# A change to a kernel

A Trainium2 kernel in raw Bass. Each change is traced through the code before it is run; then its result is given, and at the end why.

## The inputs

From the reference program:

~~~python
D_MODEL = 1024
BATCH = 1
SEQ = 256
DEPTH = 2
HEAD_DIM = 64
BRANCH_DIM = 512
CONV_CH = BRANCH_DIM
CONV_K = 3
ATT_HEADS = BRANCH_DIM // HEAD_DIM
ATT_DIM = ATT_HEADS * HEAD_DIM
RWKV_HEADS = BRANCH_DIM // HEAD_DIM
RWKV_DIM = RWKV_HEADS * HEAD_DIM
DECAY_LORA = 64
AAA_LORA = 64
GATE_LORA = 128
N_BRANCH = 3
MIX_DIM = CONV_CH + ATT_DIM + RWKV_DIM
MOBA_BLOCK = 256
MOBA_TOPK = 3
MOBA_Q_CHUNK = 32
ROPE_THETA = 10000.0
D_FF = 2816
N_EXPERTS = 8
EXPERT_TOPK = 2
MOE_ROWS = 256
LN_EPS = 1e-5
GN_EPS = 64e-5
DN_ALPHA = (2 * DEPTH) ** 0.25
DN_BETA = (8 * DEPTH) ** -0.25
N_DENSE = (DEPTH + 1) // 2
N_MOE = DEPTH // 2
IN_SPLITS = [CONV_CH] * 3 + [ATT_DIM] * 3 + [RWKV_DIM] * 3 + [DECAY_LORA, AAA_LORA, GATE_LORA] + [D_MODEL] * N_BRANCH
P_TOTAL = sum(IN_SPLITS)
SHIFT_DIM = 3 * RWKV_DIM + DECAY_LORA + AAA_LORA + GATE_LORA
kernel_name = "hybrid_conv_moba_rwkv7_deepnorm_moe"
_drawn_inputs = setup_inputs
def setup_inputs(seed: int = 0) -> dict:
    key = jax.random.key(seed)
    ks = jax.random.split(key, 32)
    n = lambda i, shape, s: jax.random.normal(ks[i], shape, jnp.float32) * s
    L = DEPTH
    return {
        "x": n(0, (BATCH, SEQ, D_MODEL), 1.0),
        "w_in": n(1, (L, D_MODEL, P_TOTAL), D_MODEL ** -0.5),
        "conv_w": n(2, (L, CONV_K, CONV_CH), CONV_K ** -0.5),
        "shift_mu": jax.random.uniform(ks[3], (L, SHIFT_DIM), jnp.float32),
        "decay_w0": jax.random.uniform(ks[4], (L, RWKV_DIM), jnp.float32, -4.0, 0.5),
        "decay_w2": n(5, (L, DECAY_LORA, RWKV_DIM), 0.1 * DECAY_LORA ** -0.5),
        "aaa_a0": n(6, (L, RWKV_DIM), 0.1),
        "aaa_w2": n(7, (L, AAA_LORA, RWKV_DIM), AAA_LORA ** -0.5),
        "gate_w2": n(8, (L, GATE_LORA, RWKV_DIM), GATE_LORA ** -0.5),
        "k_k": 1.0 + n(9, (L, RWKV_DIM), 0.1),
        "k_a": 1.0 + n(10, (L, RWKV_DIM), 0.1),
        "r_k": n(11, (L, RWKV_HEADS, HEAD_DIM), 0.1),
        "gn_g": 1.0 + n(12, (L, RWKV_DIM), 0.1),
        "gn_b": n(13, (L, RWKV_DIM), 0.02),
        "w_branch": n(14, (L, MIX_DIM, D_MODEL), BRANCH_DIM ** -0.5),
        "w_out": n(15, (L, D_MODEL, D_MODEL), D_MODEL ** -0.5 * DN_BETA),
        "ln1_g": 1.0 + n(16, (L, D_MODEL), 0.1),
        "ln1_b": n(17, (L, D_MODEL), 0.02),
        "ln2_g": 1.0 + n(18, (L, D_MODEL), 0.1),
        "ln2_b": n(19, (L, D_MODEL), 0.02),
        "ffn_w_gate": n(20, (N_DENSE, D_MODEL, D_FF), D_MODEL ** -0.5),
        "ffn_w_up": n(21, (N_DENSE, D_MODEL, D_FF), D_MODEL ** -0.5),
        "ffn_w_down": n(22, (N_DENSE, D_FF, D_MODEL), D_FF ** -0.5 * DN_BETA),
        "router_w": n(23, (N_MOE, D_MODEL, N_EXPERTS), D_MODEL ** -0.5),
        "moe_w_gate": n(24, (N_MOE, N_EXPERTS, D_MODEL, D_FF), D_MODEL ** -0.5),
        "moe_w_up": n(25, (N_MOE, N_EXPERTS, D_MODEL, D_FF), D_MODEL ** -0.5),
        "moe_w_down": n(26, (N_MOE, N_EXPERTS, D_FF, D_MODEL), D_FF ** -0.5 * DN_BETA),
    }
def setup_inputs(seed=0):
    import zlib
    import numpy as np
    out = dict(_drawn_inputs(seed))
    spreads = {}
    factors = {'decay_w2': 8.0, 'aaa_a0': 5.771, 'k_k': 8.0, 'k_a': 2.775, 'gn_g': 3.312, 'gn_b': 8.0}
    for name, (base, spread) in spreads.items():
        noise = np.random.default_rng([zlib.crc32(name.encode()), seed]).standard_normal(out[name].shape)
        drawn = base * np.exp(spread * noise) if base else spread * noise
        out[name] = __import__('jax').numpy.asarray(drawn.astype(out[name].dtype))
    for name, factor in factors.items():
        out[name] = (out[name] * factor).astype(out[name].dtype)
    return out
~~~

## The kernel

This version passes the check below. Parts that the changes do not touch are left out, as marked.

~~~python
import math
from contextlib import ExitStack
import numpy as np
import concourse.bass as bass
from concourse import mybir
F32 = mybir.dt.float32
F32R = mybir.dt.float32r
I32 = mybir.dt.int32
U32 = mybir.dt.uint32
ALU = mybir.AluOpType
ACT = mybir.ActivationFunctionType
AX = mybir.AxisListType
P = 128
T = 256
D = 1024
KD = D // P
NT = T // P
# ... lines 18 to 20 left out
BT = BR // P
DFF = 2816
NPAIR = DFF // (2 * P)
NE = 8
# ... lines 25 to 27 left out
UN = 2048
# ... lines 29 to 41 left out
SEGMENTS = (("rkv", 3072, 7, 7), ("conv", 0, 6, 6), ("gate0", 4864, 4, 4), ("branch0", 0, 2, 4),
# ... lines 43 to 46 left out
MIX_UNITS = sum(s[2] for s in SEGMENTS)
MIX_JOBS = sum(s[3] for s in SEGMENTS)
FFN_UNITS = 3 * NPAIR
MOE_U0 = 2 * MIX_UNITS + FFN_UNITS
DVE_U0 = MOE_U0 - 1
END_U = MOE_U0 + NE * FFN_UNITS
def layer_unit(l):
    return l * (MIX_UNITS + FFN_UNITS)
# ... lines 55 to 67 left out
def trunk(nc, x, x_t, w_in, w_branch, w_out, w2, gate_w2, par, const, const_att, const_moe, ln_gb,
          router, ffn_gate, ffn_up, ffn_down, moe_gate, moe_up, moe_down, out):
    ctx = ExitStack()
    with ctx:
# ... lines 72 to 79 left out
        w_hi = [sb(f"w_hi{i}", [P, UN], F32R) for i in range(3)]
        w_lo = [sb(f"w_lo{i}", [P, UN], F32R) for i in range(3)]
        x_hi = sb("x_hi", [P, KD, T], F32R)
        x_lo = sb("x_lo", [P, KD, T], F32R)
        o_hi = sb("o_hi", [P, BT, T], F32R)
        o_lo = sb("o_lo", [P, BT, T], F32R)
        xtok_at = place["at"]
        merged = sb("merged", [P, KD, T])
        xtok = sb_at("xtok", [P, NT, D], xtok_at)
# ... lines 89 to 122 left out
        sil = sb("sil", [P, 2, NT, P])
        hid = sb("hid", [P, 2, NT, P])
        sel = sb("sel", [P, NT, P])
        selg = sb("selg", [P, NT, P])
        selgt = sb("selgt", [P, T])
# ... lines 128 to 132 left out
        posm = sb("posm", [P, NT, NE])
        gsel = sb("gsel", [P, NT, NE])
        assert place["at"] <= sc_at
        gb = sb_at("gb", [P, 2, D], sc_at)
        W = [nc.alloc_psum_tensor(f"W{i}", [P, 512], F32) for i in range(3)]
        Y = [nc.alloc_psum_tensor(f"Y{i}", [P, 512], F32) for i in range(4)]
        E = nc.alloc_psum_tensor("E", [P, 512], F32)
# ... lines 140 to 144 left out
        def tiles(ap, n=2):
            return ap.rearrange("p (m t) -> p m t", m=n)
# ... lines 147 to 150 left out
        S = {}
        def sem(name):
            if name not in S:
                S[name] = ctx.enter_context(nc.semaphore(name))
            return S[name]
# ... lines 156 to 158 left out
        w_used = sem("w_used")
# ... lines 160 to 177 left out
        def _(sp):
            def load(u, i, first, second):
                if u >= 3:
# ... lines 181 to 183 left out
                    sp.wait_ge(hi_done, split)
                    sp.wait_ge(lo_pool, split)
                    if u - 3 >= DVE_U0:
                        sp.wait_ge(lo_dve, split_dve)
                sp.dma_start(*first).then_inc(raw_full[u % 3], 16)
                sp.dma_start(*second).then_inc(raw_full[u % 3], 16)
            def load_cols(u, i, w, col):
                d = raw[u % 3][:].rearrange("p (k c) -> p k c", k=KD)
                s = w[:, bass.ds(col, 256)].rearrange("(k p) c -> p k c", p=P)
                load(u, i, (d[:, 0:4, :], s[:, 0:4, :]), (d[:, 4:8, :], s[:, 4:8, :]))
            def load_gate_up(u, i, wg, wu, row, col):
                d = raw[u % 3][:].rearrange("p (k c) -> p k c", k=KD)
                g, v = (w[bass.ds(row, D), bass.ds(col, P)].rearrange("(k p) c -> p k c", p=P) for w in (wg, wu))
                load(u, i, (d[:, :, 0:P], g), (d[:, :, P:2 * P], v))
            def load_rows(u, i, w, row, n=2):
                d = raw[u % 3][:].rearrange("p (k c) -> p k c", k=n)
# ... lines 200 to 206 stand in the diff
                    load_rows(u + 4, i + j - 1, wd, row_hid + 256 * j - 256)
                load_rows(u + 2, i + NPAIR - 1, wd, row_hid + 256 * (NPAIR - 1))
            sp.dma_start(xf[:], x_t).then_inc(sem("x_full"), 16)
            sp.dma_start(cst[:], const).then_inc(sem("cst_full"), 16)
            sp.dma_start(prm[:], par).then_inc(sem("prm_full"), 16)
            for l in range(L):
                for kind, where, n, _ in SEGMENTS:
                    u = layer_unit(l) + UNIT0[kind]
# ... lines 215 to 220 left out
                    elif n % 3 == 0 and u >= 3:
                        with sp.Fori(0, n // 3) as i:
# ... lines 223 to 225 left out
                        for q in range(n):
                            load_cols(u + q, 0, w_in[l], where + 256 * q)
                u = layer_unit(l) + MIX_UNITS
# ... lines 229 to 243 stand in the diff
                expert_loads(END_U)
            sp.wait_ge(sem("out_ready"), 1)
            sp.dma_start(out.rearrange("(n p) d -> p n d", p=P), xtok[:]).then_inc(sem("out_stored"), 16)
            sp.wait_ge(sem("out_stored"), 16)
        @block.tensor
        def _(pe):
            def mm3(out_ap, lhs, rhs, start, stop):
                nc.tensor.matmul(out_ap, lhs[0], rhs[1], start=start, stop=False)
                nc.tensor.matmul(out_ap, lhs[1], rhs[0], start=False, stop=False)
                return nc.tensor.matmul(out_ap, lhs[0], rhs[0], start=False, stop=stop)
            def unit_ready(u, i=0):
                pe.wait_ge(lo_pool, u + 1 + 3 * i)
                if u >= DVE_U0:
                    pe.wait_ge(lo_dve, u + 1 - DVE_U0 + 3 * i)
# ... lines 258 to 261 left out
            def proj_unit(u, j, i=0):
                unit_ready(u, i)
                bank = job_bank(j, i)
                wh, wl = (w[u % 3][:].rearrange("p (k c) -> p k c", k=KD) for w in (w_hi, w_lo))
# ... lines 266 to 270 left out
                last.then_inc(w_used, 1)
            def branch_unit(l, b, u, j):
# ... lines 273 to 275 left out
                wh, wl = (w[u % 3][:].rearrange("p (k c) -> p k c", k=BT) for w in (w_hi, w_lo))
                for h in range(2):
                    bank = job_bank(j + h)
# ... lines 279 to 283 left out
                    last.then_inc(w_used if h else sem("half_done"), 1)
            def out_unit(l, q, u):
# ... lines 286 to 289 left out
                wh, wl = (w[u % 3][:].rearrange("p (k c) -> p k c", k=2) for w in (w_hi, w_lo))
                for k in range(2):
                    kk = 2 * q + k
                    for t in range(NT):
                        tk = slice(t * P, (t + 1) * P)
# ... lines 295 to 299 left out
            def units(l, kind, a, b):
                u0, j0 = layer_unit(l) + UNIT0[kind], l * MIX_JOBS + JOB0[kind]
                if kind == "rkv" and a == 0 and l == 0:
                    pe.wait_ge(sem("x_hi_ready"), 1)
                    pe.wait_ge(sem("x_lo_ready"), 1)
                if kind == "out":
                    for q in range(a, b):
                        out_unit(l, q, u0 + q).then_inc(w_used, 1)
# ... lines 308 to 320 left out
            def transpose(out_ap, in_ap):
                return nc.tensor.transpose(out_ap, in_ap, ident)
# ... lines 323 to 349 left out
            def scores(l, p):
# ... lines 351 to 353 left out
                for u in range(8):
                    c, h = divmod(u, 4)
                    bank = Y[(1 + u) % 4]
# ... lines 357 to 369 left out
            def level(l, p, v):
                n = 2 * l + p
                at = 2 * (LEVELS - 1) * n + 2 * (v - 1)
                for c in range(NT):
                    pe.wait_ge(sem("x_ready"), at + c + 1)
# ... lines 375 to 431 left out
            def attention(l):
# ... lines 433 to 442 left out
                for h in range(8):
                    bank = tiles(Y[(2 + h) % 4][:], 4)
# ... lines 445 to 458 left out
                for h in range(8):
                    pe.wait_ge(sem("pt_ready"), 8 * l + h + 1)
                    o = tiles((E if h < 4 else Y[3])[:])[(h % 2) * HD:(h % 2 + 1) * HD, (h // 2) % 2, :]
                    hc = slice(h * HD, (h + 1) * HD)
                    nc.tensor.matmul(o, vatt[:, 0, hc], pr[:, h, 0:2, :].rearrange("p a b -> p (a b)"), start=True, stop=False)
                    last = nc.tensor.matmul(o[:, P:T], vatt[:, 1, hc], pr[:, h, 2, :], start=False, stop=True)
                last.then_inc(sem("att_done"), 1)
            def norm_transposes(m):
                pe.wait_ge(sem("xn_ready"), m + 1)
                for k in range(KD):
                    for t in range(NT):
# ... lines 470 to 537 stand in the diff
            for l in range(L):
                for name, *args in TIMELINE:
                    if name in handlers:
# ... lines 541 to 547 stand in the diff
            pe.wait_ge(sem("x_lo_ready"), 13)
            for t in range(NT):
                for k in range(KD):
                    last = nc.tensor.matmul(E[:, t * NE:(t + 1) * NE], xf[:, k, t * P:(t + 1) * P], rt_s[:, k, :],
                                            start=k == 0, stop=k == KD - 1)
# ... lines 553 to 555 left out
            nc.tensor.matmul(E[:, 32:40], strict, m0, start=True, stop=True)
            nc.tensor.matmul(E[:, 40:48], ones, m0, start=True, stop=False)
            nc.tensor.matmul(E[:, 40:48], strict, m1, start=False, stop=True)
            nc.tensor.matmul(E[:, 48:56], ones, m0, start=True, stop=False)
            nc.tensor.matmul(E[:, 48:56], ones, m1, start=False, stop=True).then_inc(sem("place_done"), 1)
# ... lines 561 to 564 left out
        def _(act):
            link = chained(act, "act_chain")
            A = nc.scalar.activation
            def split_hi(u, i=0):
                act.wait_ge(raw_full[u % 3], UD * (u // 3 + 1 + i))
                if u >= 3:
                    act.wait_ge(w_used, u - 2 + 3 * i)
                A(w_hi[u % 3][:], raw[u % 3][:], ACT.Copy).then_inc(hi_done, 1)
            def out_of_bank(kind, q, u, j, i=0):
                act.wait_ge(w_used, u + 1 + 3 * i)
# ... lines 575 to 577 left out
                A(dst, tiles(W[j % 3][:]), func).then_inc(bank_free[j % 3], 1)
# ... lines 579 to 600 left out
            def shift(l):
                act.wait_ge(sem("shift_ready"), l + 1)
                link(A(rkvl[0:64, 12, :], rkvl[0:64, 12, :], ACT.Tanh))
                A(rkvl[:, 13, :], rkvl[:, 13, :], ACT.Sigmoid).then_inc(sem("lora_in_ready"), 1)
            def lora(l, p):
# ... lines 606 to 616 left out
                A(t3[:], t2[:], ACT.Exp, scale=KAPPA).then_inc(sem("act_t3"), 1)
                act.wait_ge(sem("act_t3"), n + 1)
                A(t2[:], t2[:], ACT.Exp, scale=-KAPPA)
                A(small[:, 4:6], small[:, 4:6], ACT.Exp, scale=-KAPPA).then_inc(sem("exp_ready"), 1)
            def norm(l, p):
                n = 2 * l + p
                act.wait_ge(sem("ss_done"), n + 1)
                A(td[:].rearrange("p m t -> p (m t)"), Y[2][:], ACT.Sqrt).then_inc(sem("knorm_ready"), 1)
            def prep(l, p):
# ... lines 626 to 628 left out
                A(bktok[:].rearrange("p c v -> p (c v)"), Y[0][:], ACT.Copy).then_inc(sem("tok_ready"), 1)
            def copy_x(n, v):
                at = 2 * (LEVELS - 1) * n + 2 * v
                for c in range(NT):
                    act.wait_ge(sem("x_done"), at + c + 1)
                    A(xm[:, 4 * c:4 * c + 4, :], tiles(Y[c][:], 4), ACT.Copy).then_inc(sem("x_ready"), 1)
            def scores(l, p):
                copy_x(2 * l + p, 0)
            def level(l, p, v):
                n = 2 * l + p
                at = 2 * (LEVELS - 1) * n + 2 * (v - 1)
                for c in range(NT):
                    act.wait_ge(sem("mx_done"), at + c + 1)
                    A(mt[:, 4 * c:4 * c + 4, :], tiles(Y[c][:], 4), ACT.Copy).then_inc(sem("mx_ready"), 1)
# ... lines 643 to 655 left out
            def attention(l):
# ... lines 657 to 667 left out
                for h in range(8):
                    act.wait_ge(sem("pt_done"), 8 * l + h + 1)
                    A(pr[:, h, :, :].rearrange("p s q -> p (s q)"), Y[h % 3][:, 0:3 * P], ACT.Copy).then_inc(sem("pt_ready"), 1)
                act.wait_ge(sem("att_done"), l + 1)
                act.wait_ge(w_used, layer_unit(l) + UNIT0["branch0"] + 2)
                A(o_hi[:, 0:2, :], tiles(E[:]), ACT.Copy)
                A(o_hi[:, 2:4, :], tiles(Y[3][:]), ACT.Copy).then_inc(sem("o_hi_ready"), 1)
                act.wait_ge(sem("o_lo_ready"), 3 * l + 2)
                act.dma_start(gb[:], ln_gb[2 * l]).then_inc(sem("gb_full"), 16)
            def osplit(l, b):
# ... lines 678 to 682 left out
                act.wait_ge(w_used, layer_unit(l) + (UNIT0["branch1"] + 2 if b else 0))
                A(o_hi[:], src[:, 0:BT, :], ACT.Copy).then_inc(sem("o_hi_ready"), 1)
            def msplit(l):
                act.wait_ge(sem("gated"), 8 * (l + 1))
                A(x_hi[:], merged[:], ACT.Copy).then_inc(sem("mhi_ready"), 1)
# ... lines 688 to 691 left out
                act.dma_start(xtok[:], (spill if l else x).rearrange("(n p) d -> p n d", p=P)).then_inc(sem("xres_full"), 16)
# ... lines 693 to 695 left out
            def ln_scale(m):
                act.wait_ge(sem("ln_var_ready"), m + 1)
                A(small[:, 50:52], tiles(small[:, 80:84])[:, :, 1], ACT.Sqrt, bias=small[:, 9:10]).then_inc(sem("ln_sd_ready"), 1)
            def ln_split(m):
# ... lines 700 to 742 stand in the diff
            act.wait_ge(sem("prm_full"), 16)
            act.wait_ge(sem("x_full"), 16)
            A(x_hi[:], xf[:], ACT.Copy).then_inc(sem("x_hi_ready"), 1)
            split_hi(0)
            split_hi(1)
            handlers = {"units": units, "shift": shift, "lora": lora, "norm": norm, "prep": prep, "scores": scores,
                        "level": level, "finish": finish, "attention": attention, "osplit": osplit, "msplit": msplit}
            for l in range(L):
                for name, *args in TIMELINE:
                    if name in handlers:
                        handlers[name](l, *args)
                ln_scale(2 * l)
                ln_split(2 * l)
# ... lines 756 to 762 stand in the diff
                    act.dma_start(spill.rearrange("(n p) d -> p n d", p=P), xtok[:]).then_inc(sem("spilled"), 16)
            act.wait_ge(sem("logits_done"), 1)
            act.wait_ge(sem("top_ready"), 1)
            for t in range(NT):
                last = A(route[:, t, 16:17], route[:, t, 17:18], ACT.Exp)
# ... lines 768 to 777 stand in the diff
            link = chained(pool, "pool_chain")
            def split_lo(u, i=0):
                pool.wait_ge(hi_done, u + 1 + 3 * i)
                c = slice(UN - POOL_MOE if u >= DVE_U0 else 0, UN)
                nc.gpsimd.tensor_tensor(w_lo[u % 3][:, c], raw[u % 3][:, c], w_hi[u % 3][:, c].bitcast(F32), ALU.subtract)\
                    .then_inc(lo_pool, 1)
            def units(l, kind, a, b):
                u0, q = layer_unit(l) + UNIT0[kind], a
                if (b - a) // 3 >= 2:
                    with pool.Fori(0, (b - a) // 3) as i:
# ... lines 788 to 790 left out
                for q in range(q, b):
                    split_lo(u0 + q + 2)
# ... lines 793 to 795 left out
            def scale_xtok(m):
                pool.wait_ge(sem("gb_full"), 16 * (m + 1))
                pool.wait_ge(sem("xnt_done"), 4 * (m + 1))
                for s, op in ((0, ALU.mult), (1, ALU.add)):
                    for t in range(NT):
                        last = nc.gpsimd.tensor_tensor(xtok[:, t, :], xtok[:, t, :], gb[:, s, :], op)
# ... lines 802 to 817 stand in the diff
            nc.gpsimd.memset(small[:, 9:10], LN_EPS).then_inc(sem("eps_ready"), 1)
            nc.gpsimd.memset(ar[:], 0.0).then_inc(sem("ar_zero"), 1)
            split_lo(0)
            split_lo(1)
            for l in range(L):
                for name, *args in TIMELINE:
                    if name == "units":
                        units(l, *args)
                    elif name == "attention":
# ... lines 827 to 838 stand in the diff
            V = nc.vector
            def mark(ins, name, value):
                ins.then_inc(sem(name), 1)
                dve.wait_ge(sem(name), value)
            def split_lo(u, i=0):
                dve.wait_ge(hi_done, u + 1 + 3 * i)
                c = slice(0, UN - POOL_MOE)
                V.tensor_tensor(w_lo[u % 3][:, c], raw[u % 3][:, c], w_hi[u % 3][:, c].bitcast(F32), ALU.subtract)\
                    .then_inc(lo_dve, 1)
            def units(l, kind, a, b):
                u0, j0 = layer_unit(l) + UNIT0[kind], l * MIX_JOBS + JOB0[kind]
# ... lines 850 to 854 left out
            def gate_unit(l, b, q, u, j):
# ... lines 856 to 859 left out
                for h in range(2):
                    if h == 0:
                        dve.wait_ge(sem("half_done"), 2 * (3 * l + b) + q + 1)
                    else:
                        dve.wait_ge(w_used, u + 1)
# ... lines 865 to 867 left out
                    V.tensor_tensor(dst, tiles(W[(j + h) % 3][:]), sgate[:, ft, :], ALU.mult).then_inc(free, 1)
# ... lines 869 to 1036 left out
            def msplit(l):
                dve.wait_ge(sem("mhi_ready"), l + 1)
                V.tensor_tensor(x_lo[:], merged[:], x_hi[:].bitcast(F32), ALU.subtract).then_inc(sem("mlo_ready"), 1)
            def layer_norm(m, added):
                for t in range(NT):
                    for h in range(2):
                        part = xtok[:, t, h * 512:(h + 1) * 512]
# ... lines 1044 to 1054 left out
                for t in range(NT):
                    last = V.tensor_scalar(xtok[:, t, :], xtok[:, t, :], small[:, 80 + 2 * t:81 + 2 * t],
                                           small[:, 54 + t:55 + t], ALU.subtract, ALU.mult)
                mark(last, "xn_ready", m + 1)
            def feature_major(m, l, which):
                for k in range(4):
                    dve.wait_ge(sem("xnt_done"), 4 * m + k + 1)
                    for kk in (2 * k, 2 * k + 1):
                        last = V.tensor_scalar(xf[:, kk, :], tiles(Y[k][:])[:, kk % 2, :], par_col(l, f"ln{which}_g", kk),
                                               par_col(l, f"ln{which}_b", kk), ALU.mult, ALU.add)
                    mark(last, "xf_ready", 4 * m + k + 1)
                for k in range(4):
                    dve.wait_ge(sem("x_hi_ready"), 4 * m + k + 2)
# ... lines 1068 to 1100 stand in the diff
                for t in range(NT):
                    r = route[:, t, :]
                    link(V.tensor_copy(r[:, 0:8], E[:, t * NE:(t + 1) * NE]))
                    link(V.max(r[:, 8:16], r[:, 0:8]))
                    link(V.max_index(idx[:, t, :], r[:, 8:16], r[:, 0:8]))
                    link(V.tensor_copy(r[:, 18:20], idx[:, t, 0:2]))
                    last = V.tensor_tensor(r[:, 17:18], r[:, 9:10], r[:, 8:9], ALU.subtract)
                mark(last, "top_ready", 1)
                dve.wait_ge(sem("gexp_ready"), 1)
                for t in range(NT):
# ... lines 1111 to 1114 left out
                    link(V.tensor_scalar(r[:, 24:32], i8, r[:, 18:19], None, ALU.is_equal))
                    link(V.tensor_scalar(r[:, 32:40], i8, r[:, 19:20], r[:, 22:23], ALU.is_equal, ALU.mult))
                    link(V.scalar_tensor_tensor(gsel[:, t, :], r[:, 24:32], r[:, 21:22], r[:, 32:40], ALU.mult, ALU.add))
                    last = V.scalar_tensor_tensor(r[:, 40:48], i8, r[:, 19:20], r[:, 24:32], ALU.is_equal, ALU.add)
                mark(last, "mask_ready", 1)
                dve.wait_ge(sem("place_done"), 1)
                for t in range(NT):
                    r = route[:, t, :]
                    link(V.scalar_tensor_tensor(r[:, 48:56], E[:, 32 + 8 * t:40 + 8 * t], 1.0, r[:, 40:48], ALU.add, ALU.mult))
# ... lines 1124 to 1148 stand in the diff
                        "scores": scores, "level": level, "chain": chain, "finish": finish, "attention": attention,
                        "osplit": osplit, "msplit": msplit}
            for l in range(L):
                for name, *args in TIMELINE:
                    if name in handlers:
                        handlers[name](l, *args)
                dve.wait_ge(sem("xres_full"), 16 * (l + 1))
                dve.wait_ge(w_used, layer_unit(l) + MIX_UNITS)
# ... lines 1157 to 1163 stand in the diff
                    feature_major(1, 0, 2)
# ... lines 1165 to 1173 stand in the diff
            for t in range(NT):
                link(V.tensor_tensor(xtok[:, t, :], xtok[:, t, :], gb[:, 0, :], ALU.mult))
            V.tensor_tensor(xtok[:, 0, :], xtok[:, 0, :], gb[:, 1, :], ALU.add)
            V.tensor_tensor(xtok[:, 1, :], xtok[:, 1, :], gb[:, 1, :], ALU.add).then_inc(sem("out_ready"), 1)
def constants():
# ... lines 1179 to 1187 left out
    row = np.arange(2 * P)[None, :] + 0 * i
    moe = np.concatenate([np.ones((P, P)), row, row[:, :NE]], 1)
    return [np.ascontiguousarray(c, dtype=np.float32) for c in (general, att, moe)]
def kernel(**inputs):
# ... lines 1192 to 1204 left out
    general, att, moe = constants()
# ... lines 1206 to 1221 left out
~~~

## The check

Each version is built for the chip and then run in the instruction-level simulator with its race detector on. The run must end, and the outputs must be finite and agree with the reference within bounds. A version can fail by a data race, a semaphore race, a deadlock, NaN or inf, wrong values, a read of memory that it has not written, or a refusal by the build. The simulator fills memory that was never written with NaN and refuses most reads of bytes that still belong to an earlier tile. The race detector takes semaphore waits and drains, with what follows from them, as order. Queue order serves between TensorE's matmuls and transposes, except in the row-tile case below; on another engine it does not order a compute instruction's write after an earlier compute instruction's read, whatever the distance. It also counts as data races, when nothing orders them, two engines on one PSUM bank and 32-partition quadrant, reads included; two matmuls from different row tiles of one tiling mode into one bank and quadrant; and two Pool instructions in which different Q7 cores both read or both write the same 16 partitions, the cores being counted from each operand's start partition. A wait on an engine's compute instruction covers its earlier compute instructions. Most reads of SBUF or PSUM bytes last written under another tensor's name are refused, padding included.

## Change 1, to the kernel above

~~~diff
--- before.py
+++ after.py
@@ -200,7 +200,7 @@
                 s = w[bass.ds(row, n * P), :].rearrange("(k p) c -> p k c", p=P)
                 h = n // 2
                 load(u, i, (d[:, 0:h, :], s[:, 0:h, :]), (d[:, h:n, :], s[:, h:n, :]))
-            def ffn_loads(u, i, wg, wu, wd, row_in, row_hid):
+            def pair_loads(u, i, wg, wu, wd, row_in, row_hid):
                 with sp.Fori(1, NPAIR) as j:
                     load_gate_up(u + 2, i + j - 1, wg, wu, row_in, 256 * j)
                     load_gate_up(u + 3, i + j - 1, wg, wu, row_in, 256 * j + P)
@@ -229,15 +229,16 @@
                 if l == 0:
                     load_gate_up(u, 0, ffn_gate, ffn_up, 0, 0)
                     load_gate_up(u + 1, 0, ffn_gate, ffn_up, 0, P)
-                    ffn_loads(u, 0, ffn_gate, ffn_up, ffn_down, 0, 0)
+                    pair_loads(u, 0, ffn_gate, ffn_up, ffn_down, 0, 0)
             def expert_loads(u):
-                with sp.Fori(0, NE) as e:
-                    ffn_loads(u, NPAIR * e, moe_gate, moe_up, moe_down, D * e, DFF * e)
-                    nxt = (e + 1) % NE
-                    load_gate_up(u + 3, NPAIR * e + NPAIR - 1, moe_gate, moe_up, D * nxt, 0)
-                    load_gate_up(u + 4, NPAIR * e + NPAIR - 1, moe_gate, moe_up, D * nxt, P)
-            load_gate_up(MOE_U0, 0, moe_gate, moe_up, 0, 0)
-            load_gate_up(MOE_U0 + 1, 0, moe_gate, moe_up, 0, P)
+                def first_pair(v, i, row):
+                    load_gate_up(v, i, moe_gate, moe_up, row, 0)
+                    load_gate_up(v + 1, i, moe_gate, moe_up, row, P)
+                first_pair(u, 0, 0)
+                with sp.Fori(0, NE - 1) as e:
+                    pair_loads(u, NPAIR * e, moe_gate, moe_up, moe_down, D * e, DFF * e)
+                    first_pair(u + 3, NPAIR * e + NPAIR - 1, D * e + D)
+                pair_loads(u, NPAIR * (NE - 1), moe_gate, moe_up, moe_down, D * (NE - 1), DFF * (NE - 1))
             expert_loads(MOE_U0)
             sp.wait_ge(sem("flag_ready"), 1)
             with sp.If(sp.value_load(flag[0:1, 0:1], min_val=0, max_val=1)):
@@ -470,68 +471,86 @@
                         last = transpose(tiles(Y[k // 2][:])[:, k % 2, t * P:(t + 1) * P], xtok[:, t, k * P:(k + 1) * P])
                     if k % 2:
                         last.then_inc(sem("xnt_done"), 1)
-            def ffn(u, i, g, nt, x_ready):
-                def gate_up(u, i, f, par_f):
-                    unit_ready(u, i)
-                    if not isinstance(f, int) or f >= 2:
-                        pe.wait_ge(sem("hid_ready"), f - 1)
-                    bank = tiles(W[par_f][:])
-                    wh, wl = (w[u % 3][:].rearrange("p (k c) -> p k c", k=KD) for w in (w_hi, w_lo))
+            def gate_up(u, i, f, nt):
+                unit_ready(u, i)
+                odd, f = f
+                if not isinstance(f, int) or f >= 2:
+                    pe.wait_ge(sem("hid_ready"), f - 1)
+                bank = tiles(W[odd][:])
+                wh, wl = (w[u % 3][:].rearrange("p (k c) -> p k c", k=KD) for w in (w_hi, w_lo))
+                for t in range(nt):
+                    tk = slice(t * P, (t + 1) * P)
+                    for k in range(KD):
+                        last = mm3(bank[:, t, :], (x_hi[:, k, tk], x_lo[:, k, tk]), (wh[:, k, :], wl[:, k, :]),
+                                   k == 0, k == KD - 1)
+                last.then_inc(w_used, 1)
+            def hid_transposes(g, nt):
+                pe.wait_ge(sem("hid_ready"), 2 * g + 2)
+                for s in range(2):
+                    for t in range(nt):
+                        last = transpose(tiles(W[2][:], 4)[:, 2 * s + t, :], hid[:, s, t, :])
+                last.then_inc(sem("ht_done"), 1)
+            def down(u, i, g, nt, first, final):
+                unit_ready(u, i)
+                pe.wait_ge(sem("hlo_ready"), g + 1)
+                wh, wl = (w[u % 3][:].rearrange("p (k c) -> p k c", k=2) for w in (w_hi, w_lo))
+                for s in range(2):
                     for t in range(nt):
                         tk = slice(t * P, (t + 1) * P)
-                        for k in range(KD):
-                            last = mm3(bank[:, t, :], (x_hi[:, k, tk], x_lo[:, k, tk]), (wh[:, k, :], wl[:, k, :]),
-                                       k == 0, k == KD - 1)
-                    last.then_inc(w_used, 1)
-                def hid_transposes(g):
-                    pe.wait_ge(sem("hid_ready"), 2 * g + 2)
-                    for s in range(2):
-                        for t in range(nt):
-                            last = transpose(tiles(W[2][:], 4)[:, 2 * s + t, :], hid[:, s, t, :])
-                    last.then_inc(sem("ht_done"), 1)
-                def down(u, i, g, first, final):
-                    unit_ready(u, i)
-                    pe.wait_ge(sem("hlo_ready"), g + 1)
-                    wh, wl = (w[u % 3][:].rearrange("p (k c) -> p k c", k=2) for w in (w_hi, w_lo))
-                    for s in range(2):
-                        for t in range(nt):
-                            tk = slice(t * P, (t + 1) * P)
-                            for h in range(2):
-                                c = slice(h * 512, (h + 1) * 512)
-                                last = mm3(Y[2 * t + h][:], (o_hi[:, s, tk], o_lo[:, s, tk]), (wh[:, s, c], wl[:, s, c]),
-                                           first and s == 0, final and s == 1)
-                    last.then_inc(w_used, 1)
-                x_ready()
-                gate_up(u, i, 2 * g, 0)
-                gate_up(u + 1, i, 2 * g + 1, 1)
-                gate_up(u + 2, i, 2 * g + 2, 0)
-                hid_transposes(g)
-                gate_up(u + 3, i, 2 * g + 3, 1)
-                down(u + 4, i, g, True, False)
+                        for h in range(2):
+                            c = slice(h * 512, (h + 1) * 512)
+                            last = mm3(Y[2 * t + h][:], (o_hi[:, s, tk], o_lo[:, s, tk]), (wh[:, s, c], wl[:, s, c]),
+                                       first and s == 0, final and s == 1)
+                last.then_inc(w_used, 1)
+            def first_pair(u, i, g, nt):
+                gate_up(u, i, (0, 2 * g), nt)
+                gate_up(u + 1, i, (1, 2 * g + 1), nt)
+            def middle_pairs(u, i, g, nt):
+                gate_up(u + 2, i, (0, 2 * g + 2), nt)
+                hid_transposes(g, nt)
+                gate_up(u + 3, i, (1, 2 * g + 3), nt)
+                down(u + 4, i, g, nt, True, False)
                 with pe.Fori(2, NPAIR) as j:
-                    gate_up(u + 2, i + j - 1, 2 * (g + j), 0)
-                    hid_transposes(g + j - 1)
-                    gate_up(u + 3, i + j - 1, 2 * (g + j) + 1, 1)
-                    down(u + 4, i + j - 1, g + j - 1, False, False)
-                hid_transposes(g + NPAIR - 1)
-                down(u + 2, i + NPAIR - 1, g + NPAIR - 1, False, True)
+                    gate_up(u + 2, i + j - 1, (0, 2 * (g + j)), nt)
+                    hid_transposes(g + j - 1, nt)
+                    gate_up(u + 3, i + j - 1, (1, 2 * (g + j) + 1), nt)
+                    down(u + 4, i + j - 1, g + j - 1, nt, False, False)
+            def last_down(u, i, g, nt):
+                hid_transposes(g + NPAIR - 1, nt)
+                down(u + 2, i + NPAIR - 1, g + NPAIR - 1, nt, False, True)
+            def expert_rows(n):
+                pe.wait_ge(sem("sel_ready"), n + 1)
+                for k in range(KD):
+                    for t in range(NT):
+                        last = nc.tensor.matmul(tiles(Y[2 + k // 4][:], 4)[:, k % 4, :], xtok[:, t, k * P:(k + 1) * P],
+                                                sel[:, t, :], start=t == 0, stop=t == NT - 1)
+                last.then_inc(sem("rows_done"), 1)
             def experts(u, g, q):
-                with pe.Fori(0, NE) as e:
-                    pe.wait_ge(sem("sel_ready"), q + e + 1)
+                def expert(e, follow):
+                    n = q + e
+                    middle_pairs(u, NPAIR * e, g + NPAIR * e, 1)
+                    pe.wait_ge(sem("selg_ready"), n + 1)
                     for t in range(NT):
-                        transpose(E[:, t * P:(t + 1) * P], selg[:, t, :])
-                    for k in range(KD):
-                        for t in range(NT):
-                            last = nc.tensor.matmul(tiles(Y[2 + k // 4][:], 4)[:, k % 4, :], xtok[:, t, k * P:(k + 1) * P],
-                                                    sel[:, t, :], start=t == 0, stop=t == NT - 1)
-                    last.then_inc(sem("rows_done"), 1)
-                    ffn(u, NPAIR * e, g + NPAIR * e, 1, lambda: pe.wait_ge(sem("rows_ready"), q + e + 1))
-                    pe.wait_ge(sem("yrows_ready"), q + e + 1)
+                        last = transpose(E[:, t * P:(t + 1) * P], selg[:, t, :])
+                    last.then_inc(sem("selgt_done"), 1)
+                    if follow:
+                        expert_rows(n + 1)
+                    last_down(u, NPAIR * e, g + NPAIR * e, 1)
+                    if follow:
+                        pe.wait_ge(sem("rows_ready"), n + 2)
+                        first_pair(u + FFN_UNITS, NPAIR * e, g + NPAIR * e + NPAIR, 1)
+                    pe.wait_ge(sem("yrows_ready"), n + 1)
                     for t, banks in ((0, (Y[2], Y[3])), (1, (E, W[2]))):
                         for h in range(2):
                             last = nc.tensor.matmul(banks[h][:], selgt[:, t * P:(t + 1) * P], y_sb[:, h * 512:(h + 1) * 512],
                                                     start=True, stop=True)
                         last.then_inc(sem("comb_done"), 1)
+                expert_rows(q)
+                pe.wait_ge(sem("rows_ready"), q + 1)
+                first_pair(u, 0, g, 1)
+                with pe.Fori(0, NE - 1) as e:
+                    expert(e, True)
+                expert(NE - 1, False)
             pe.wait_ge(sem("cst_full"), 16)
             handlers = {"units": units, "lora": lora, "norm": norm, "prep": prep, "scores": scores, "level": level,
                         "chain": chain, "finish": finish, "attention": attention}
@@ -541,7 +560,10 @@
                         handlers[name](l, *args)
                 norm_transposes(2 * l)
                 if l == 0:
-                    ffn(layer_unit(0) + MIX_UNITS, 0, 0, NT, lambda: pe.wait_ge(sem("x_lo_ready"), 5))
+                    pe.wait_ge(sem("x_lo_ready"), 5)
+                    first_pair(MIX_UNITS, 0, 0, NT)
+                    middle_pairs(MIX_UNITS, 0, 0, NT)
+                    last_down(MIX_UNITS, 0, 0, NT)
                     norm_transposes(1)
                     pe.wait_ge(sem("x_lo_ready"), 9)
             pe.wait_ge(sem("cmo_full"), 32)
@@ -700,43 +722,67 @@
                 for k in range(4):
                     act.wait_ge(sem("xf_ready"), 4 * m + k + 1)
                     A(x_hi[:, 2 * k:2 * k + 2, :], xf[:, 2 * k:2 * k + 2, :], ACT.Copy).then_inc(sem("x_hi_ready"), 1)
-            def ffn(u, i, g, nt):
-                def silu(f, par_f, used):
-                    act.wait_ge(w_used, used)
-                    if not isinstance(f, int) or f >= 2:
-                        act.wait_ge(sem("hid_ready"), f - 1)
-                    A(sil[:, par_f, 0:nt, :], tiles(W[par_f][:])[:, 0:nt, 0:P], ACT.Silu).then_inc(sem("silu_ready"), 1)
-                def hid_hi(g, used):
-                    act.wait_ge(sem("ht_done"), g + 1)
-                    act.wait_ge(w_used, used)
-                    A(o_hi[:, 0:2, 0:nt * P], tiles(W[2][:])[:, :, 0:nt * P], ACT.Copy).then_inc(sem("hhi_ready"), 1)
+            def silu(f, nt, used):
+                odd, f = f
+                act.wait_ge(w_used, used)
+                if not isinstance(f, int) or f >= 2:
+                    act.wait_ge(sem("hid_ready"), f - 1)
+                A(sil[:, odd, 0:nt, :], tiles(W[odd][:])[:, 0:nt, 0:P], ACT.Silu).then_inc(sem("silu_ready"), 1)
+            def hid_hi(g, nt, used):
+                act.wait_ge(sem("ht_done"), g + 1)
+                act.wait_ge(w_used, used)
+                A(o_hi[:, 0:2, 0:nt * P], tiles(W[2][:])[:, :, 0:nt * P], ACT.Copy).then_inc(sem("hhi_ready"), 1)
+            def first_pair(u, i, g, nt):
                 split_hi(u + 2, i)
-                silu(2 * g, 0, u + 1 + 3 * i)
+                silu((0, 2 * g), nt, u + 1 + 3 * i)
                 split_hi(u + 3, i)
-                silu(2 * g + 1, 1, u + 2 + 3 * i)
-                with act.Fori(1, NPAIR) as j:
-                    v, w = u + 3 * (i + j - 1), i + j - 1
-                    split_hi(u + 4, w)
-                    silu(2 * (g + j), 0, v + 3)
-                    hid_hi(g + j - 1, v + 2)
-                    split_hi(u + 5, w)
-                    silu(2 * (g + j) + 1, 1, v + 4)
+                silu((1, 2 * g + 1), nt, u + 2 + 3 * i)
+            def pair(u, i, g, nt, j, ahead):
+                v, w = u + 3 * (i + j - 1), i + j - 1
+                split_hi(u + 4, w)
+                silu((0, 2 * (g + j)), nt, v + 3)
+                hid_hi(g + j - 1, nt, v + 2)
+                split_hi(u + 5, w)
+                silu((1, 2 * (g + j) + 1), nt, v + 4)
+                if ahead:
                     split_hi(u + 6, w)
-                v = u + 3 * (i + NPAIR - 1)
-                split_hi(u + 4, i + NPAIR - 1)
-                hid_hi(g + NPAIR - 1, v + 2)
-            def experts(u, g, q):
-                with act.Fori(0, NE) as e:
-                    act.wait_ge(sem("rows_done"), q + e + 1)
-                    A(selgt[:], E[:, 0:T], ACT.Copy)
+            def middle_pairs(u, i, g, nt, ahead=True):
+                with act.Fori(1, NPAIR if ahead else NPAIR - 1) as j:
+                    pair(u, i, g, nt, j, True)
+                if not ahead:
+                    pair(u, i, g, nt, NPAIR - 1, False)
+            def last_down(u, i, g, nt, ahead=True):
+                if ahead:
+                    split_hi(u + 4, i + NPAIR - 1)
+                hid_hi(g + NPAIR - 1, nt, u + 2 + 3 * (i + NPAIR - 1))
+            def experts(u, g, q, cold):
+                def rows_hi(n):
+                    act.wait_ge(sem("rows_done"), n + 1)
                     for s in range(2):
                         last = A(x_hi[:, 4 * s:4 * s + 4, 0:P], tiles(Y[2 + s][:], 4), ACT.Copy)
                     last.then_inc(sem("rows_hi"), 1)
-                    ffn(u, NPAIR * e, g + NPAIR * e, 1)
+                def expert(e, follow):
+                    n = q + e
+                    middle_pairs(u, NPAIR * e, g + NPAIR * e, 1, follow)
+                    act.wait_ge(sem("selgt_done"), n + 1)
+                    A(selgt[:], E[:, 0:T], ACT.Copy)
+                    if follow:
+                        rows_hi(n + 1)
+                    last_down(u, NPAIR * e, g + NPAIR * e, 1, follow)
                     act.wait_ge(w_used, u + FFN_UNITS * (e + 1))
                     for h in range(2):
                         last = A(y_sb[:, h * 512:(h + 1) * 512], Y[h][:], ACT.Copy)
                     last.then_inc(sem("yrows_ready"), 1)
+                    if follow:
+                        first_pair(u + FFN_UNITS, NPAIR * e, g + NPAIR * e + NPAIR, 1)
+                if cold:
+                    split_hi(u)
+                    split_hi(u + 1)
+                rows_hi(q)
+                first_pair(u, 0, g, 1)
+                with act.Fori(0, NE - 1) as e:
+                    expert(e, True)
+                expert(NE - 1, False)
             act.dma_start(w2_s[:], w2[0]).then_inc(sem("w2_full"), 16)
             act.dma_start(gw2_s[:], gate_w2[0]).then_inc(sem("gw2_full"), 16)
             act.wait_ge(sem("eps_ready"), 1)
@@ -756,7 +802,9 @@
                 if l == 0:
                     act.wait_ge(sem("xtok_ready"), 1)
                     act.dma_start(gb[:], ln_gb[1]).then_inc(sem("gb_full"), 16)
-                    ffn(layer_unit(0) + MIX_UNITS, 0, 0, NT)
+                    first_pair(MIX_UNITS, 0, 0, NT)
+                    middle_pairs(MIX_UNITS, 0, 0, NT)
+                    last_down(MIX_UNITS, 0, 0, NT)
                     ln_scale(1)
                     ln_split(1)
                     act.wait_ge(sem("xtok_ready"), 2)
@@ -768,10 +816,10 @@
             last.then_inc(sem("gexp_ready"), 1)
             act.wait_ge(sem("xtok_ready"), 3)
             act.dma_start(gb[:], ln_gb[3]).then_inc(sem("gb_full"), 16)
-            experts(MOE_U0, NPAIR, 0)
+            experts(MOE_U0, NPAIR, 0, False)
             act.wait_ge(sem("flag_ready"), 1)
             with act.If(act.value_load(flag[0:1, 0:1], min_val=0, max_val=1)):
-                experts(END_U, NPAIR * (NE + 1), NE)
+                experts(END_U, NPAIR * (NE + 1), NE, True)
             ln_scale(3)
         @block.gpsimd
         def _(pool):
@@ -802,16 +850,23 @@
                         if s == 0 or t == 0:
                             link(last)
                 last.then_inc(sem("xtok_ready"), 1)
-            def ffn(u, i):
-                split_lo(u + 2, i)
-                split_lo(u + 3, i)
-                with pool.Fori(1, NPAIR) as j:
+            def ffn(u, i, ahead=True):
+                with pool.Fori(1, NPAIR if ahead else NPAIR - 1) as j:
                     for s in range(3):
                         split_lo(u + 4 + s, i + j - 1)
-                split_lo(u + 4, i + NPAIR - 1)
-            def experts(u):
-                with pool.Fori(0, NE) as e:
+                if ahead:
+                    split_lo(u + 4, i + NPAIR - 1)
+                else:
+                    split_lo(u + 4, NPAIR - 2 + i)
+                    split_lo(u + 5, NPAIR - 2 + i)
+            def experts(u, cold):
+                for s in range(0 if cold else 2, 4):
+                    split_lo(u + s)
+                with pool.Fori(0, NE - 1) as e:
                     ffn(u, NPAIR * e)
+                    split_lo(u + FFN_UNITS + 2, NPAIR * e)
+                    split_lo(u + FFN_UNITS + 3, NPAIR * e)
+                ffn(u, NPAIR * (NE - 1), False)
             nc.gpsimd.memset(small[:], 0.0).then_inc(sem("pool_zero"), 1)
             pool.wait_ge(sem("pool_zero"), 1)
             link(nc.gpsimd.memset(small[:, 8:9], GN_EPS))
@@ -827,12 +882,14 @@
                         attention(l)
                 scale_xtok(2 * l)
                 if l == 0:
-                    ffn(layer_unit(0) + MIX_UNITS, 0)
+                    split_lo(MIX_UNITS + 2)
+                    split_lo(MIX_UNITS + 3)
+                    ffn(MIX_UNITS, 0)
                     scale_xtok(1)
-            experts(MOE_U0)
+            experts(MOE_U0, False)
             pool.wait_ge(sem("flag_ready"), 1)
             with pool.If(pool.value_load(flag[0:1, 0:1], min_val=0, max_val=1)):
-                experts(END_U)
+                experts(END_U, True)
         @block.vector
         def _(dve):
             link = chained(dve, "dve_chain")
@@ -1068,33 +1125,42 @@
                     c = slice(2 * k, 2 * k + 2)
                     V.tensor_tensor(x_lo[:, c, :], xf[:, c, :], x_hi[:, c, :].bitcast(F32), ALU.subtract)\
                         .then_inc(sem("x_lo_ready"), 1)
-            def ffn(u, i, g, nt, moe):
-                def hidden(f, par_f, g_last):
-                    dve.wait_ge(sem("silu_ready"), f + 1)
-                    if not isinstance(f, int) or f >= 2:
-                        dve.wait_ge(sem("ht_done"), g_last)
-                    V.tensor_tensor(hid[:, par_f, 0:nt, :], sil[:, par_f, 0:nt, :], tiles(W[par_f][:])[:, 0:nt, P:2 * P],
-                                    ALU.mult).then_inc(sem("hid_ready"), 1)
-                def hid_lo(g):
-                    dve.wait_ge(sem("hhi_ready"), g + 1)
-                    V.tensor_tensor(o_lo[:, 0:2, 0:nt * P], tiles(W[2][:])[:, :, 0:nt * P],
-                                    o_hi[:, 0:2, 0:nt * P].bitcast(F32), ALU.subtract).then_inc(sem("hlo_ready"), 1)
-                def lo(u, i):
-                    if moe:
-                        split_lo(u, i)
-                lo(u + 2, i)
-                hidden(2 * g, 0, g)
-                lo(u + 3, i)
-                hidden(2 * g + 1, 1, g)
-                with dve.Fori(1, NPAIR) as j:
-                    lo(u + 4, i + j - 1)
-                    hidden(2 * (g + j), 0, g + j)
-                    hid_lo(g + j - 1)
-                    lo(u + 5, i + j - 1)
-                    hidden(2 * (g + j) + 1, 1, g + j)
-                    lo(u + 6, i + j - 1)
-                lo(u + 4, i + NPAIR - 1)
-                hid_lo(g + NPAIR - 1)
+            def hidden(f, nt, transposed):
+                odd, f = f
+                dve.wait_ge(sem("silu_ready"), f + 1)
+                if not isinstance(f, int) or f >= 2:
+                    dve.wait_ge(sem("ht_done"), transposed)
+                V.tensor_tensor(hid[:, odd, 0:nt, :], sil[:, odd, 0:nt, :], tiles(W[odd][:])[:, 0:nt, P:2 * P],
+                                ALU.mult).then_inc(sem("hid_ready"), 1)
+            def hid_lo(g, nt):
+                dve.wait_ge(sem("hhi_ready"), g + 1)
+                V.tensor_tensor(o_lo[:, 0:2, 0:nt * P], tiles(W[2][:])[:, :, 0:nt * P],
+                                o_hi[:, 0:2, 0:nt * P].bitcast(F32), ALU.subtract).then_inc(sem("hlo_ready"), 1)
+            def expert_lo(u, i, nt):
+                if nt == 1:
+                    split_lo(u, i)
+            def first_pair(u, i, g, nt):
+                expert_lo(u + 2, i, nt)
+                hidden((0, 2 * g), nt, g)
+                expert_lo(u + 3, i, nt)
+                hidden((1, 2 * g + 1), nt, g)
+            def pair(u, i, g, nt, j, ahead):
+                expert_lo(u + 4, i + j - 1, nt)
+                hidden((0, 2 * (g + j)), nt, g + j)
+                hid_lo(g + j - 1, nt)
+                expert_lo(u + 5, i + j - 1, nt)
+                hidden((1, 2 * (g + j) + 1), nt, g + j)
+                if ahead:
+                    expert_lo(u + 6, i + j - 1, nt)
+            def middle_pairs(u, i, g, nt, ahead=True):
+                with dve.Fori(1, NPAIR if ahead else NPAIR - 1) as j:
+                    pair(u, i, g, nt, j, True)
+                if not ahead:
+                    pair(u, i, g, nt, NPAIR - 1, False)
+            def last_down(u, i, g, nt, ahead=True):
+                if ahead:
+                    expert_lo(u + 4, i + NPAIR - 1, nt)
+                hid_lo(g + NPAIR - 1, nt)
             def routing():
                 dve.wait_ge(sem("logits_done"), 1)
                 i8 = cmo[:, E_I8:E_I8 + NE]
@@ -1124,25 +1190,47 @@
                     link(V.tensor_scalar(posm[:, t, :], r[:, 48:56], -1.0, None, ALU.add))
                 link(V.reduce_max(small[:, 48:49], E[:, 48:56], AX.X))
                 mark(V.tensor_scalar(flag[:, 0:1], small[:, 48:49], P + 0.5, None, ALU.is_gt), "flag_ready", 1)
-            def experts(u, g, q, chunk):
+            def experts(u, g, q, chunk, cold):
                 iota = cmo[:, E_IOTA + chunk * P:E_IOTA + (chunk + 1) * P]
-                with dve.Fori(0, NE) as e:
+                def select(e):
                     for t in range(NT):
-                        slot, gate = posm[:, t, bass.ds(e, 1)], gsel[:, t, bass.ds(e, 1)]
-                        V.tensor_scalar(sel[:, t, :], iota, slot, None, ALU.is_equal)
-                        last = V.tensor_scalar(selg[:, t, :], iota, slot, gate, ALU.is_equal, ALU.mult)
+                        last = V.tensor_scalar(sel[:, t, :], iota, posm[:, t, bass.ds(e, 1)], None, ALU.is_equal)
                     last.then_inc(sem("sel_ready"), 1)
-                    dve.wait_ge(sem("rows_hi"), q + e + 1)
+                def rows_lo(n):
+                    dve.wait_ge(sem("rows_hi"), n + 1)
                     for s in range(2):
                         c = slice(4 * s, 4 * s + 4)
                         last = V.tensor_tensor(x_lo[:, c, 0:P], tiles(Y[2 + s][:], 4), x_hi[:, c, 0:P].bitcast(F32), ALU.subtract)
                     last.then_inc(sem("rows_ready"), 1)
-                    ffn(u, NPAIR * e, g + NPAIR * e, 1, True)
+                def expert(e, follow):
+                    n = q + e
+                    for t in range(NT):
+                        last = V.tensor_scalar(selg[:, t, :], iota, posm[:, t, bass.ds(e, 1)], gsel[:, t, bass.ds(e, 1)],
+                                               ALU.is_equal, ALU.mult)
+                    last.then_inc(sem("selg_ready"), 1)
+                    if follow:
+                        select(e + 1)
+                    middle_pairs(u, NPAIR * e, g + NPAIR * e, 1, follow)
+                    if follow:
+                        rows_lo(n + 1)
+                    last_down(u, NPAIR * e, g + NPAIR * e, 1, follow)
+                    if follow:
+                        first_pair(u + FFN_UNITS, NPAIR * e, g + NPAIR * e + NPAIR, 1)
                     for t, banks in ((0, (Y[2], Y[3])), (1, (E, W[2]))):
-                        dve.wait_ge(sem("comb_done"), 2 * (q + e) + t + 1)
+                        dve.wait_ge(sem("comb_done"), 2 * n + t + 1)
                         for h in range(2):
                             part = facc[:, t, h * 512:(h + 1) * 512]
-                            V.tensor_tensor(part, part, banks[h][:], ALU.add)
+                            last = V.tensor_tensor(part, part, banks[h][:], ALU.add)
+                    last.then_inc(sem("facc_ready"), 1)
+                if cold:
+                    split_lo(u)
+                    split_lo(u + 1)
+                select(0)
+                rows_lo(q)
+                first_pair(u, 0, g, 1)
+                with dve.Fori(0, NE - 1) as e:
+                    expert(e, True)
+                expert(NE - 1, False)
             dve.wait_ge(sem("x_hi_ready"), 1)
             V.tensor_tensor(x_lo[:], xf[:], x_hi[:].bitcast(F32), ALU.subtract).then_inc(sem("x_lo_ready"), 1)
             handlers = {"units": units, "shift": shift, "conv": conv, "lora": lora, "norm": norm, "prep": prep,
@@ -1157,7 +1245,9 @@
                 layer_norm(2 * l, lambda t, h: Y[2 * t + h][:])
                 feature_major(2 * l, l, 1)
                 if l == 0:
-                    ffn(MIX_UNITS, 0, 0, NT, False)
+                    first_pair(MIX_UNITS, 0, 0, NT)
+                    middle_pairs(MIX_UNITS, 0, 0, NT)
+                    last_down(MIX_UNITS, 0, 0, NT)
                     dve.wait_ge(w_used, layer_unit(1))
                     dve.wait_ge(sem("xtok_ready"), 1)
                     layer_norm(1, lambda t, h: Y[2 * t + h][:])
@@ -1165,9 +1255,9 @@
             routing()
             link(V.memset(facc[:], 0.0))
             dve.wait_ge(sem("xtok_ready"), 3)
-            experts(MOE_U0, NPAIR, 0, 0)
+            experts(MOE_U0, NPAIR, 0, 0, False)
             with dve.If(dve.value_load(flag[0:1, 0:1], min_val=0, max_val=1)):
-                experts(END_U, NPAIR * (NE + 1), NE, 1)
+                experts(END_U, NPAIR * (NE + 1), NE, 1, True)
             link(V.engine_nop())
             layer_norm(3, lambda t, h: facc[:, t, h * 512:(h + 1) * 512])
             dve.wait_ge(sem("gb_full"), 64)
~~~

### Trace

1. The hunks in diff order.
 - SP loads: `ffn_loads` becomes `pair_loads`. The first two units of each expert load through `first_pair`, with no wrap load after expert 7. Touches raw slots `u % 3` and `raw_full`.
 - PE: `ffn` is split into `first_pair`, `middle_pairs` and `last_down`. `experts` is pipelined, with the next expert's rows and first pair issued before this expert's combine. Touches W[0..2], Y[0..3], E, `selg_ready`, `selgt_done`.
 - PE layer-0 call: same pieces in order.
 - ACT: the same split, `selgt` copied later, `y_sb` copied before the next first pair, `cold` splits for END_U.
 - ACT calls: `cold` False, then True.
 - Pool: the same unit schedule, `ahead` and `cold`.
 - DVE: the same split, `select` runs one expert ahead, `facc` adds come after the next first pair and increment the new `facc_ready`.
 - DVE calls: as for ACT.

2. Do the unit numbers still line up? NPAIR is 11 and FFN_UNITS is 33, a multiple of 3, so slots repeat per expert. SP `pair_loads` covers relative units 2 to 32: j=1 gives 2, 3 and 4 (`u + 4, i + j - 1`), j=10 gives 29, 30 and 31, and the tail gives `u + 2 + 30` = 32. `first_pair(u + 3, NPAIR*e + NPAIR - 1, ...)` gives u+33e+33 and +34, with row D*(e+1). For e=6 that is expert 7's pair, and the last call stands outside the loop. No load reaches past expert 7. The loads agree.

3. Do the splits agree with them? On ACT, `first_pair` splits 2 and 3, `pair` j=1 splits 4, 5, 6, and j=10 splits 31, 32 and, if ahead, 33; `last_down` splits 34. For the last expert 33 and 34 are skipped. Pool: j=1..9 covers 4..30, then `u + 4` and `u + 5` at 9 + i give 31 and 32. DVE follows ACT. Units 0 and 1 of END_U were formerly split ahead; now `cold` does them on ACT, Pool (`range(0, 4)`) and DVE. MOE_U0 and +1 come from the earlier ahead splits, as `cold=False` expects; some of those DVE lines are left out, but the change leaves them alone. Counts agree.

4. Can the new order lock? For expert e the tail on PE is: `selg` transposes, `expert_rows(n+1)`, last transposes, last `down`, wait `rows_ready` n+2, first pair, wait `yrows_ready` n+1, combine.
 - ACT goes `selgt`, `rows_hi`, split, `hid_hi`, wait w_used u+33(e+1), `y_sb`, first pair.
 - DVE goes `rows_lo`, `expert_lo`, `hid_lo`, first pair, then `comb_done`.
 - The w_used value is met by the last `down`, which precedes the first pair on PE. `rows_ready` needs only `rows_hi`, which needs only `rows_done`. Split of the next unit 3 needs w_used from the next unit 0, issued before PE needs unit 3. `selg_ready` and `sel_ready` for n+1 are raised before DVE's middle pairs. No cycle shows.

5. Are the SBUF buffers safe to rewrite?
 - `sel` for e+1 is written at the start of DVE's expert e. PE's read for e ended at `rows_done`, followed by ACT's `rows_hi` and DVE's wait in `rows_lo(n)`. Ordered.
 - `selg` for e+1 follows DVE's wait on `comb_done` of e, and those matmuls come after the transposes. Ordered.
 - `selgt` is rewritten after `selgt_done`, which follows the former combine on PE. `y_sb` is rewritten after a w_used value that also follows it.
 - `x_hi` columns 0..127 are rewritten after `rows_done` n+1, issued after the last `gate_up` of expert e. `x_lo` follows through `rows_hi`. All close.

6. PSUM banks read by the delayed `facc` adds: Y[2], Y[3], E, W[2]. Who rewrites each next?
 - E: the `selg` transposes of e+1 wait `selg_ready` n+2. DVE raises that after the adds of e, and a wait on an engine's compute instruction covers its earlier compute instructions. Closed.
 - Y[2], Y[3]: `expert_rows` of the later expert comes after that same wait. With nt=1, `down` writes only `Y[2*t + h]` with t=0, which is Y[0] and Y[1]. Closed. Those two were copied before `yrows_ready`. Closed too.
 - W[2]: rewritten by `hid_transposes(g)` in the next `middle_pairs`, well before the `selg_ready` wait.

7. What does that `hid_transposes` wait for? Take e=0 in the first call: next g = 11+11 = 22.
 - PE after its combine enters `expert(1)`: `gate_up(u + 2, i, (0, 2*g + 2))` waits lo_pool and lo_dve for relative unit 2, and `hid_ready` 45. Then `hid_transposes(22)` waits `hid_ready` 46.
 - DVE order in expert 0's tail: `first_pair` does `expert_lo(u + 2)`, `hidden` 44 (`hid_ready` to 45), `expert_lo(u + 3)`, `hidden` 45 (`hid_ready` to 46). Only after those does DVE wait `comb_done` 1 and 2 and run `V.tensor_tensor(part, part, banks[h][:], ALU.add)` on (E, W[2]).
 - Thus every DVE count that PE waits for between combine and transposes is raised before the adds. Do the Pool or ACT counts carry the adds? Pool's `split_lo` waits `hi_done`; ACT's split of unit 2 waits `raw_full` and w_used. Neither awaits anything DVE does after the adds.

8. Is there another line that orders it? The adds end with `.then_inc(sem("facc_ready"), 1)`. No printed wait in the new PE, ACT, Pool or DVE code names `facc_ready`. The old code had DVE run the adds before the next `ffn`, so its `hid_ready` covered them; moving `first_pair` ahead removed that cover. Could program order on PE serve? It orders PE's own combine and transposes, not DVE's read of W[2].

9. Is it the same bank and quadrant? `tiles(W[2][:], 4)[:, 2*s + t, :]` lands in W[2] columns 0..127 and 256..383 on all 128 partitions; the add with h=1, t=1 reads all 512 columns of W[2]. The transposes overwrite bytes that the add may not yet have read, and the Trainium skill's PSUM page counts a TensorE write against a VectorE read in one bank and quadrant as a collision. One `gate_up` of 24 matmuls stands between, which gives time but no order. The pair recurs for e=0 to 6.

10. Remaining places. The second call starts with `select(0)` after the last adds in DVE order, and PE waits `sel_ready` 9, so W[2], E and Y are covered there. Layer 0 keeps the old order. W[0] and W[1] of the next first pair wait `hid_ready` f-1, raised after DVE read the bank. These close.

11. Forecast: loads, splits, waits and values hold together, and no deadlock appears. The fault met first is W[2]: PE's first `hid_transposes` of expert 1 against DVE's `facc` add of expert 0, with `facc_ready` raised and never awaited. That is an unordered PSUM write after read, expected as a data race.

Verdict before the run: it fails with a data race (chance of passing: 5 in 100).

### Result

The version failed with a data race.

~~~text
PsumBankConflict: PSUM bank conflict (core 0): PE WRITE(W2) and the earlier DVE READ(W2) both use PSUM bank 2, partitions 0-31, and nothing orders them: the earlier instruction is DVE instruction #735 and engine PE is only synchronized with DVE instructions through #731.
Prior Instruction I-10923 : DVE TensorTensor out=[dt.float32@facc_94_set+1536:[[2048, 128], [1, 512]]] in=[dt.float32@facc_94_set+1536:[[2048, 128], [1, 512]], dt.float32@W2_set:[[512, 128], [1, 512]]] op=AluOpType.add  update:S[facc_ready]++1
Current Instruction I-6316 :  PE Matmult wait:S[hid_ready]>=R[PE_tmp_6313] out=[dt.float32@W2_set:[[512, 128], [1, 128]]] in=[dt.float32@cst_64_set:[[1536, 128], [1, 128]], dt.float32@hid_97_set:[[512, 128], [1, 128]]] start_tensor_calc=True stop_tensor_calc=True is_transpose=True tile_size=(128, 128) tile_position=(0, 0) 
~~~

## Trying a fix

Steps 7 to 9 found this: the PE write of `W2` waiting on `hid_ready` is the transpose, and DVE #735, raising `facc_ready`, the last add. PE is synchronized only through #731. PE must await `facc_ready` before the next expert's transposes; `expert`'s head serves both calls.

~~~diff
--- before.py
+++ after.py
@@ -529,4 +529,5 @@
                 def expert(e, follow):
                     n = q + e
+                    pe.wait_ge(sem("facc_ready"), n)
                     middle_pairs(u, NPAIR * e, g + NPAIR * e, 1)
                     pe.wait_ge(sem("selg_ready"), n + 1)
~~~

`facc_ready` reaches n once the adds of expert n - 1 end, so the wait covers every read of `W[2]` before `hid_transposes` writes it. Expert 0 waits for 0, and the second call starts at 8. DVE needs only the next first pair and the combine, both issued on PE before the wait, so no cycle forms. A second fault hidden behind this one, perhaps in left-out lines, is the main risk. Chance of passing: 86 in 100.

The patched version passed the check.

The patched version passed, so the wait cures the race in the simulator; it was not run on a chip. It also holds back `gate_up(u + 2, ...)`, which writes W[0], so that overlap with the adds is given up. "PE must await `facc_ready`" is too strong: `selg_ready` n + 1 also follows the adds. "DVE needs only" omits ACT's `hi_done` and `silu_ready`; these too rest on earlier work.

## Why change 1 failed

The deciding rule, from the check and the Trainium skill's PSUM page, is that a TensorE write and a VectorE read of one bank and quadrant must be ordered. Before the change PE opened each expert with a wait on `sel_ready`, raised after the previous adds, so that also protected W[2]; `select` running ahead removed that cover, and moving `first_pair` ahead of the adds removed the cover of `hid_ready`. On a chip that page gives `PSUM_COLLISION` and wrong data if they overlap.

The trace in hindsight. The forecast was right. Step 7 decided it, by showing that `hid_ready` 46 is raised before DVE waits `comb_done`; steps 8 and 9 closed it. Step 8 names only `hid_ready` as the former cover and passes over the old `sel_ready` wait. Step 3 leaned on left-out DVE lines for the early splits of MOE_U0. Step 5 writes `rows_done` n+1 where `rows_hi(n + 1)` waits for the count n + 2; the order it claims still holds. Step 10 passes over the two `cold` splits that DVE runs before `select(0)` in the second call; the order it claims still holds. The patched version, with one wait added, shows no failure from the doubts closed in steps 2 to 6 and 10.

To carry over. When a change moves a PSUM reader behind other work on its engine, check that the next writer into that bank on another engine still awaits, directly or through a third engine, at least one semaphore count raised after the read.
